# A change to a kernel

A Trainium2 kernel in raw Bass. Each change is traced through the code before it is run; then its result is given, and at the end why.

## The inputs

From the reference program:

~~~python
D_MODEL = 1024
BATCH = 1
SEQ = 512
DEPTH = 1
CHUNK = 64
N_PREV_CHUNKS = 8
BAND = (N_PREV_CHUNKS + 1) * CHUNK
HEAD_DIM = 64
H_A = 8
H_B = 4
V_DIM_B = 2 * HEAD_DIM
W_A = H_A * HEAD_DIM
QK_B = H_B * 2 * HEAD_DIM
W_B = H_B * V_DIM_B
REL_CLIP = 128
N_REL = 2 * REL_CLIP + 1
ROT_DIM = HEAD_DIM // 4
ROPE_THETA = 500000.0
D_FF = 4 * D_MODEL
Q_BLOCK = 128
LN_EPS = 1e-5
RMS_EPS = 1e-5
NEG_INF = -1e30
DEEPNORM_ALPHA = (2.0 * DEPTH) ** 0.25
DEEPNORM_BETA = (8.0 * DEPTH) ** -0.25
N_GATES = 2
IN_COLS = 3 * W_A + 2 * QK_B + W_B + N_GATES * D_MODEL
GDN_HEADS = 4
GDN_HEAD_DIM = 128
GDN_WIDTH = GDN_HEADS * GDN_HEAD_DIM
GDN_CONV = 4
GDN_CHUNK = 64
DIL_HEADS = 8
DIL_HEAD_DIM = 64
DIL_WIDTH = DIL_HEADS * DIL_HEAD_DIM
DIL_PATTERNS = ((128, 1), (512, 4), (2048, 16))
BAND_BLOCK = 128
MIX_WIDTH = GDN_WIDTH + DIL_WIDTH
IN_COLS_2 = 3 * GDN_WIDTH + GDN_WIDTH + 2 * GDN_HEADS + 3 * DIL_WIDTH
D_FF_2 = 2816
FFN_CONV = 3
EPS = 1e-6
_drawn_inputs = setup_inputs
def setup_inputs(seed=0):
    out = dict(first_inputs(seed))
    for name, value in second_inputs(seed + 1).items():
        if name != "x":
            out[name + "_2"] = value
    return out
def setup_inputs(seed=0):
    import zlib
    import numpy as np
    out = dict(_drawn_inputs(seed))
    spreads = {}
    factors = {'b_gate': 5.35,
     'rel_bias': 2.824,
     'lambda_q1': 64.0,
     'lambda_q2': 3.346,
     'lambda_k2': 5.142,
     'subln_g': 3.553,
     'norm1_w_2': 3.73,
     'gdn_norm_w_2': 6.157,
     'norm2_w_2': 10.81,
     'final_norm_w_2': 8.017}
    for name, (base, spread) in spreads.items():
        noise = np.random.default_rng([zlib.crc32(name.encode()), seed]).standard_normal(out[name].shape)
        drawn = base * np.exp(spread * noise) if base else spread * noise
        out[name] = __import__('jax').numpy.asarray(drawn.astype(out[name].dtype))
    for name, factor in factors.items():
        out[name] = (out[name] * factor).astype(out[name].dtype)
    return out
~~~

## The kernel

This version passes the check below. Parts that the changes do not touch are left out, as marked.

~~~python
import math
from contextlib import ExitStack
import numpy as np
import concourse.bass as bass
from concourse import mybir
F32 = mybir.dt.float32
F32R = mybir.dt.float32r
I32 = mybir.dt.int32
ALU = mybir.AluOpType
ACT = mybir.ActivationFunctionType
AX = mybir.AxisListType
S = 512
D = 1024
ALPHA = 2.0 ** 0.25
LAM_INIT = 0.8 - 0.6 * math.exp(-0.3 * 0)
NEG = -1e30
# ... lines 17 to 19 left out
for _name, _n in (("b_gate", 16), ("ln1_g", 8), ("ln1_b", 8), ("ln2_g", 8), ("ln2_b", 8), ("n1", 8), ("n2", 8),
                  ("nf", 8), ("conv", 48), ("fconv", 132), ("subln", 1), ("gdn", 1)):
    PCOLS[_name] = _at
    _at += _n
# ... lines 24 to 30 stand in the diff
    f = np.arange(128)[None, :]
    c = np.zeros((128, 5, 128), np.float32)
    c[:, C_ID] = p == f
# ... lines 34 to 37 left out
    c[:, C_MEAN] = 1.0 / D
    c[:, C_ONE] = 1.0
    c[:, C_DIAG] = np.where((f // 64) <= (p // 64), 0.0, NEG)
    g = np.zeros((128, N_G, 128), np.float32)
    same = (p // 64) == (f // 64)
    g[:, G_TRI] = same & (p <= f)
# ... lines 44 to 53 stand in the diff
    dist = p + 384 - j
    mult = ((dist >= 0) & (dist <= 128)).astype(np.float64)
    mult += (dist >= 0) & (dist % 4 == 0)
    mult += (dist >= 0) & (dist % 16 == 0)
    strips[:, 1] = np.where(mult > 0, np.log(np.maximum(mult, 1)), NEG)
    d = np.arange(128) % 64
    inv = (np.float32(500000.0) ** (-np.arange(0, 16, 2, dtype=np.float32) / np.float32(16))).astype(np.float32)
# ... lines 61 to 102 left out
def k_order(name):
    return (4, 5, 6, 7, 0, 1, 2, 3) if name == "w_o_2" else tuple(range(steps_of(name)))
# ... lines 105 to 111 stand in the diff
    st = {"loads": 0, "splits": 0, "lows": 0, "taken": 0, "done": 0}
    def do(*item):
        work.append(item)
# ... lines 115 to 266 left out
        later.append(lambda u=u: start(side, unit_a, u))
# ... lines 268 to 273 left out
        later.append(lambda n=n: do("rope", n))
        n = project("w_in", 12 + u, STEPS_B)
        do("ropein", n)
        later.append(lambda n=n: do("rope", n))
        n = project("w_in", 16 + u, STEPS_B)
        do("plain", n)
        later.append(lambda u=u: start(side, unit_b, u))
# ... lines 281 to 293 left out
        for half in (range(4), range(4, 8)):
# ... lines 295 to 339 left out
    for kind, i in FF1:
# ... lines 341 to 382 left out
    for t in range(18):
# ... lines 384 to 420 left out
        if t in (5, 11):
            later.append(lambda u=u: start(side, heads, u))
    run(side, 99)
# ... lines 424 to 459 stand in the diff
    run(side, 99)
    def gdn_scan():
        for c in range(8):
            if c > 0:
                do("scan1", c)
                yield
            do("scan2", c)
# ... lines 467 to 514 left out
    for kind, i in FF2:
# ... lines 516 to 550 left out
WORK = order_of_work()
RANK = {}
_counts = {}
for _item in WORK:
    _counts[_item[0]] = _counts.get(_item[0], 0) + 1
    RANK[_item] = _counts[_item[0]]
def at(*item):
    return RANK[item]
# ... lines 559 to 574 stand in the diff
        "convw": ("cw",), "baf": ("baf",), "baturn": ("ba",), "wba": ("wba_lo",), ("gates2", 0): ("bet", "absal"),
        ("gates2", 1): ("w1",), ("gates2", 3): ("gg",), ("gates2", 4): ("gs",), ("gates2", 5): ("kend_arg",),
# ... lines 577 to 598 left out
for _shared, _kinds in SHARED.items():
    _count = 0
    for _item in WORK:
        for _name in _kinds.get(_item, _kinds.get(_item[0], ())):
            _count += 1
            VALUES[(_name, *_item)] = _shared, _count
# ... lines 605 to 616 stand in the diff
        turn[ring] += 1
        bank[item] = b
        before[item] = holds.get(b)
        holds[b] = item
    for item in WORK:
        if item[0] == "ring":
            rings[item[1]] = item[2]
            turn[item[1]] = 0
        elif item == ("gates2", 4):
            place(("sums2",))
        elif item == ("rmsrows", 4):
# ... lines 628 to 634 stand in the diff
    return bank, before
BANK, BEFORE = place_banks()
# ... lines 637 to 650 left out
    r = SCORE_NO["score", u, i]
    return (22 if u < 8 else XF if u < 10 else 24) + r % 4
# ... lines 653 to 660 stand in the diff
GATE_HOMES = (41, 42, 43, 44, 45, 46, 47, 32, 33, 34, 35, 20, 21, 37, 38, 39)
STRIP_B, COS, SIN, ANG, TURN = 36, 37, 38, 39, 40
# ... lines 663 to 666 left out
KTM, VTM, QTM, GK, GQ = 0, 4, 8, 12, 16
CU, CT, BAF = 20, 23, 28
DEC, EG, LT, AT, GT = 32, 8, 24, 20, 32
# ... lines 670 to 687 left out
    def wait_ge(self, sem, value):
        if value > self.seen.get(sem.name, 0):
            self.e.wait_ge(sem, value)
            self.seen[sem.name] = value
# ... lines 692 to 698 left out
def build(nc, a, out):
    ctx = ExitStack()
    with ctx:
        def sb(name, shape, dt=F32):
# ... lines 703 to 711 left out
        CC = sb("CC", [128, 5, 128])
# ... lines 713 to 716 left out
        SG = Signals(nc, ctx)
        def sig(name, *item):
            shared, value = VALUES[(name, *item)]
            return SG[shared], value
        ident, perm, mean_m, ones, diagm = (CC[:, i, :] for i in (C_ID, C_PERM, C_MEAN, C_ONE, C_DIAG))
        x2_dram = a["x2_scratch"]
        def F(i):
            return Fm[:, i, :] if i < XF else Xf[:, i - XF, :]
        def R(i):
            return Rm[:, i, :] if i < 22 else Xr[:, i - 22, :]
        def G(i):
            return Xf[:, i, :]
        def bank(*item):
            return banks[BANK[item]][:, :]
        def small(name, first=0, n=1):
            return sm[:, SM[name] + first:SM[name] + first + n]
        def col(name, i=0):
            return par[:, PCOLS[name] + i:PCOLS[name] + i + 1]
        def cg(n):
            return F(CG + n // 4)[:, 128 * (n % 4):128 * (n % 4) + 128]
# ... lines 737 to 747 stand in the diff
        def gated_home(k):
            return 24 + 2 * k if k < 4 else 16 + 2 * (k - 4)
# ... lines 750 to 819 left out
        def let_go(item):
# ... lines 821 to 861 left out
            if kind == "decay1":
                return [sig("decayed", "decay2", *i), sig("eg", "decay2", *i)]
            if kind == "kk":
                return [sig("lt", "lower", *i)]
# ... lines 866 to 882 stand in the diff
                return [sig("state", *item)]
            if kind == "scano":
                return [sig("o", "scan2", *i)]
# ... lines 886 to 929 left out
        def level_home(h, n):
            return (EG if n % 2 else DEC) + h
        def level_made(h, n):
            return SG["level"], LEVELS.index((h, n)) + 1
# ... lines 934 to 941 left out
        def tensor_engine(e):
            w = Waits(e)
            def mm(o, l, r, first=True, last=True):
                return e.matmul(o, l, r, start=first, stop=last)
            def tr(o, x):
                return e.transpose(o, x, ident)
            def bank_free(*item):
                if BEFORE[item] is not None:
                    for s, v in let_go(BEFORE[item]):
                        w.wait_ge(s, v)
            for what, *i in WORK:
                if what == "mm":
# ... lines 954 to 962 left out
                    for part in parts_of(name, j, k):
                        w.wait_ge(*part)
# ... lines 965 to 984 left out
                elif what == "rope":
# ... lines 986 to 989 left out
                    mm(bank("rope", n), perm, F(rope_home(n))).then_inc(SG["permuted"], 1)
# ... lines 991 to 1025 left out
                elif what == "vtok":
                    u, j = i
                    t = j // 2
                    w.wait_ge(SG["pt"], at("turn", u, j))
# ... lines 1030 to 1044 left out
                elif what == "means":
# ... lines 1046 to 1048 left out
                    mm(bank("means", norm), mean_m, F(SUM1)).then_inc(SG["p_norm"], 1)
# ... lines 1050 to 1089 left out
                elif what == "betas":
# ... lines 1091 to 1095 left out
                    for part in parts_of("w_in_2", 0, k):
                        w.wait_ge(*part)
# ... lines 1098 to 1102 left out
                    mm(b, hi, xh, False, k == 7).then_inc(SG["betas"], 1)
# ... lines 1104 to 1127 left out
                elif what == "gates2" and i[0] == 4:
                    w.wait_ge(*sig("gg", "gates2", 3))
                    w.wait_ge(SG["cg"], 64)
# ... lines 1131 to 1135 left out
                elif what == "decay1":
                    h, = i
                    w.wait_ge(*sig("gt", "decay0", h))
                    bank_free("decay1", h)
                    mm(bank("decay1", h), ones, F(GT + h)).then_inc(SG["p_delta"], 1)
                elif what == "decay2":
# ... lines 1142 to 1206 stand in the diff
                        m = mm(bank("scan1", c)[part, s], F(GK + h)[:, tok], F(STATE + c % 2)[:, s])
                    m.then_inc(SG["p_delta"], 1)
# ... lines 1209 to 1216 stand in the diff
                        m = mm(bank("scan2", c)[:, s], F(KTM + h)[part, 128 * t:128 * t + 128], u[h])
                    m.then_inc(SG["p_delta"], 1)
                    w.wait_ge(*sig("qd", "lower", 3))
                    w.wait_ge(*sig("attn", "lower", 3))
                    bank_free("scano", c)
                    if c > 0:
# ... lines 1223 to 1229 stand in the diff
                    h, = i
                    w.wait_ge(*sig("rmsed_g", "rmsn", h))
                    bank_free("gated", h)
                    for _, s in tiles4():
                        m = tr(bank("gated", h)[:, s], F(VTM + h)[:, s])
                    m.then_inc(SG["gated_turned"], 1)
        def scalar_engine(e):
            w = Waits(e)
            def act(o, x, func=ACT.Copy, **kw):
                return e.activation(o, x, func, **kw)
# ... lines 1240 to 1242 left out
            for what, *i in WORK:
# ... lines 1244 to 1254 left out
                elif what == "plain":
# ... lines 1256 to 1259 left out
                    act(F(HOMES[u][j]), b, scale=0.125 if j == 0 else 1.0).then_inc(SG["plain"], 1)
                elif what == "ropein":
# ... lines 1262 to 1265 left out
                    act(F(HOMES[u][j]), b, scale=0.125 if j == 0 else 1.0).then_inc(SG["ropein"], 1)
# ... lines 1267 to 1274 left out
                elif what == "exp":
                    u, t = i
                    w.wait_ge(SG["neg"], at("exp", u, t))
                    for j in (2 * t, 2 * t + 1):
                        p = F(p_home(u, j))[:, 0:128 * (t + 1)]
                        act(p, p, ACT.Exp, bias=soft(u, "nm", j), accum_out=soft(u, "su", j)).then_inc(SG["exped"], 1)
                elif what == "turn":
                    u, j = i
                    n = 128 * (j // 2 + 1)
                    w.wait_ge(SG["turned"], at("turn", u, j))
# ... lines 1285 to 1287 left out
                    act(F(pt_home(u, j))[:, 0:n], bank("turn", u, j)[:, 0:n]).then_inc(SG["pt"], 1)
# ... lines 1289 to 1298 left out
                elif what == "lambda":
                    w.wait_ge(*sig("lam_sums", "lambda"))
                    act(small("lam", 2, 2), small("lam", 0, 2), ACT.Exp).then_inc(SG["a_small"], 1)
# ... lines 1302 to 1312 left out
                elif what == "feat":
                    u, = i
                    w.wait_ge(SG["feated"], at("feat", u))
                    act(R(16 + 2 * u).rearrange("p (r n) -> p r n", n=4), bank("feat", u).rearrange("p (n r) -> p r n", n=4),
                        scale=small("sub")).then_inc(SG["feat_hi"], 1)
                elif what == "gate":
# ... lines 1319 to 1321 left out
                    w.wait_ge(*sig("half", "halfgate"))
# ... lines 1323 to 1328 left out
                    act(F(GATE_HOMES[j]), b, ACT.Tanh, bias=small("half", j), scale=0.5).then_inc(SG["gate"], 1)
# ... lines 1330 to 1354 left out
                elif what == "affine":
# ... lines 1356 to 1358 left out
                    act(F(j), F(j), ACT.Identity, bias=col(b, j), scale=col(g, j)).then_inc(SG["affine"], 1)
# ... lines 1360 to 1373 left out
                elif what == "splitx2":
                    j, = i
                    w.wait_ge(SG["affine"], at("affine", 1, j))
                    act(R(2 * j), F(j), scale=col("n1", j)).then_inc(SG["x2_hi"], 1)
                elif what == "wba":
                    w.wait_ge(SG["cg"], 64)
# ... lines 1380 to 1390 left out
                elif what == "convin":
# ... lines 1392 to 1394 left out
                    if j >= 4:
                        w.wait_ge(SG["tokens_turned"], at("tokens2", j - 4))
                    act(F(CT + j % 4), F(CU + j % 3), scale=small("cw", 4 * CONVS[j] + 3)).then_inc(SG["tap3"], 1)
# ... lines 1398 to 1401 left out
                elif what == "tokens2":
                    j, = i
                    w.wait_ge(SG["tokens_turned"], at("tokens2", j))
# ... lines 1405 to 1411 left out
                    act(F((KTM if j < 4 else QTM - 4 if j < 8 else VTM - 8) + j), b).then_inc(SG["tokens"], 1)
                elif what == "factors":
# ... lines 1414 to 1416 left out
                    act(v, v, ACT.Sqrt, scale=1.0 if m == 0 else 1.0 / 128).then_inc(SG["a_small"], 1)
                elif what in ("turnk", "turnq"):
                    h, = i
                    w.wait_ge(SG["turned_k" if what == "turnk" else "turned_q"], at(what, h))
                    act(F((GK if what == "turnk" else GQ) + h), bank(what, h)).then_inc(SG["gk" if what == "turnk" else "gq"], 1)
                elif what == "gates2":
                    t, = i
                    if t == 0:
                        w.wait_ge(*sig("ba", "baturn"))
                        act(small("bet", 0, 16).rearrange("p (h t) -> p h t", h=4),
                            small("ba", 0, 32).rearrange("p (t c) -> p t c", t=4)[:, :, 0:4].rearrange("p t h -> p h t"),
                            ACT.Tanh, scale=0.5).then_inc(SG["a_small"], 1)
                        w.wait_ge(SG["consts"], 80)
                        act(small("ea", 0, 4), rowp[:, 256:260], ACT.Exp).then_inc(SG["a_small"], 1)
                    elif t == 1:
                        w.wait_ge(*sig("absal", "gates2", 0))
                        act(small("e1", 0, 16), small("e1", 0, 16), ACT.Exp, scale=-1.0).then_inc(SG["a_small"], 1)
# ... lines 1434 to 1436 left out
                    elif t == 5:
                        w.wait_ge(*sig("gs", "gates2", 4))
                        act(small("gam", 0, 16), small("gs", 0, 16), ACT.Exp).then_inc(SG["a_small"], 1)
                        act(small("gend", 0, 32), small("gs", 32, 32), ACT.Exp).then_inc(SG["a_small"], 1)
                        w.wait_ge(*sig("kend_arg", "gates2", 5))
                        act(small("kend", 0, 16), small("kend", 0, 16), ACT.Exp).then_inc(SG["a_small"], 1)
# ... lines 1443 to 1469 stand in the diff
                    w.wait_ge(*sig("os", "scan2", c))
                    for h, s in tiles4():
                        m = act(F(VTM + h)[part, 128 * t:128 * t + 128], bank("scano", c)[part, s])
                    m.then_inc(SG["a_delta"], 1)
                elif what == "sqg":
                    t, = i
                    w.wait_ge(*sig("o", "scan2", 2 * t + 1))
# ... lines 1477 to 1495 left out
                elif what == "splitx3":
                    j, = i
                    w.wait_ge(SG["mixed2"], at("mixed2", NTH["w_o_2", j]))
                    act(R(2 * j), F(X2 + j), scale=col("n2", j)).then_inc(SG["x3_hi"], 1)
                elif what == "conv3":
# ... lines 1501 to 1506 left out
                    act(F(C3 + r % 6), F(U3 + r % 3), scale=col("fconv", 3 * m + 2)).then_inc(SG["tap2"], 1)
# ... lines 1508 to 1516 left out
                elif what == "final":
                    m, = i
                    w.wait_ge(SG["down2"], at("down2", NTH["w_down_end", m]))
                    act(F(X2 + m), F(X2 + m), scale=col("nf", m)).then_inc(SG["final"], 1)
        def vector_engine(e):
            w = Waits(e)
            steps = [0]
            def tt(o, x, y, op):
                return e.tensor_tensor(o, x, y, op)
# ... lines 1526 to 1529 left out
            def stt(o, x, s, y, op0, op1):
                return e.scalar_tensor_tensor(out=o, in0=x, scalar=s, in1=y, op0=op0, op1=op1)
# ... lines 1532 to 1538 left out
            for what, *i in WORK:
                if what == "low":
# ... lines 1541 to 1544 left out
                    tt(lo, Wraw[:, n % RAW, 0:width], hi.bitcast(F32), ALU.subtract).then_inc(SG["w_lo"], 1)
                elif what == "xsplit":
                    j, = i
                    w.wait_ge(SG["x_hi"], at("xsplit", j))
                    tt(R(2 * j + 1), F(j), R(2 * j).bitcast(F32), ALU.subtract).then_inc(SG["x_lo"], 1)
# ... lines 1550 to 1724 left out
                elif what == "relu2":
# ... lines 1726 to 1733 left out
                    tt(lo, f, hi.bitcast(F32), ALU.subtract).then_inc(SG["hid_lo"], 1)
                elif what == "down":
# ... lines 1736 to 1738 left out
                    if g == 0:
                        w.wait_ge(SG["y_hi"], m + 1)
                        w.wait_ge(SG["y_lo"], m + 1)
                        stt(F(m), F(m), ALPHA, b, ALU.mult, ALU.add).then_inc(SG["down"], 1)
# ... lines 1743 to 1745 left out
                elif what == "splitx2":
                    j, = i
                    w.wait_ge(SG["x2_hi"], at("splitx2", j))
                    stt(R(2 * j + 1), F(j), col("n1", j), R(2 * j).bitcast(F32), ALU.mult, ALU.subtract).then_inc(SG["x2_lo"], 1)
                elif what == "wba":
                    w.wait_ge(*sig("wba_hi", "wba"))
                    tt(R(17)[:, 0:64], F(WBA)[:, 0:64], R(16)[:, 0:64].bitcast(F32), ALU.subtract).then_inc(SG["v_small"], 1)
# ... lines 1753 to 1775 left out
                elif what == "convlast":
# ... lines 1777 to 1779 left out
                    stt(c, F(CU + j % 3), 1.0, c, ALU.add, ALU.mult).then_inc(SG["convlast"], 1)
# ... lines 1781 to 1789 left out
                elif what == "scaled":
# ... lines 1791 to 1794 left out
                    stt(F(HOMES[u][j]), b, 0.125 if j == 0 else 1.0, F(R1), ALU.mult, ALU.mult).then_inc(SG["scaled"], 1)
# ... lines 1796 to 1801 left out
                elif what in ("normk", "normq"):
# ... lines 1803 to 1805 left out
                    w.wait_ge(SG["tokens"], at("tokens2", h if key else 4 + h))
# ... lines 1807 to 1809 left out
                elif what == "gates2":
                    t, = i
                    bet, al, e1, w1, gg, tmp1 = (small(x, 0, 16) for x in ("bet", "al", "e1", "w1", "gg", "tmp1"))
                    gs, ngc, kend = small("gs", 0, 64), small("ngc", 0, 16), small("kend", 0, 16)
                    if t == 0:
# ... lines 1815 to 1822 left out
                        stt(e1, al, -1.0, al, ALU.mult, ALU.max).then_inc(SG["v_small"], 1)
# ... lines 1824 to 1844 left out
                    elif t == 5:
                        w.wait_ge(*sig("gs", "gates2", 4))
                        own(ts(ngc, gs[:, 0:16], -1.0, ALU.mult))
                        tt(kend, gs[:, 16:32], ngc, ALU.add).then_inc(SG["v_small"], 1)
# ... lines 1849 to 1852 left out
                elif what == "decay0":
                    h, = i
                    w.wait_ge(*sig("gg", "gates2", 3))
                    w.wait_ge(SG["cg"], 64)
                    tt(by_tile(F(GT + h)), every_tile(cg(G_TRI)), each_column(small("gg", 4 * h, 4)), ALU.mult).then_inc(SG["v_delta"], 1)
                elif what == "decay2":
# ... lines 1859 to 1901 stand in the diff
                    for h, s in tiles4():
                        m = tt(F(UU + c % 2)[part, s], F(VTM + h)[part, 128 * t:128 * t + 128], bank("scan1", c)[part, s],
                               ALU.subtract)
                    m.then_inc(SG["v_delta"], 1)
                elif what == "scan2":
                    c, = i
                    w.wait_ge(*sig("kus", "scan2", c))
                    w.wait_ge(*sig("gend", "gates2", 5))
                    if c == 0:
                        e.tensor_copy(F(STATE + 1), bank("scan2", c)).then_inc(SG["v_delta"], 1)
                    else:
                        w.wait_ge(*sig("state", "scan2", c - 1))
                        w.wait_ge(*sig("os", "scan2", c - 1))
# ... lines 1915 to 1917 left out
                        m.then_inc(SG["v_delta"], 1)
# ... lines 1919 to 1928 left out
                elif what == "silu":
# ... lines 1930 to 1933 left out
                    stt(z, b, 0.5, F(R1), ALU.mult, ALU.mult).then_inc(SG["zin"], 1)
                    w.wait_ge(SG["ztanh"], at("silu", h))
                    stt(z, F(ZZ[h % 2]), 1.0, z, ALU.add, ALU.mult).then_inc(SG["zs"], 1)
                elif what == "gated":
# ... lines 1938 to 1941 left out
                    stt(z, bank("gated", h), col("gdn"), z, ALU.mult, ALU.mult).then_inc(SG["gatedz"], 1)
                elif what == "gatedlow":
                    h, = i
                    w.wait_ge(SG["gated_hi"], at("gated", h))
                    tt(R(gated_home(h) + 1), F(Z[h]), R(gated_home(h)).bitcast(F32), ALU.subtract).then_inc(SG["gated_lo"], 1)
# ... lines 1947 to 1952 left out
                elif what == "splitx3":
                    j, = i
                    w.wait_ge(SG["x3_hi"], at("splitx3", j))
                    stt(R(2 * j + 1), F(X2 + j), col("n2", j), R(2 * j).bitcast(F32), ALU.mult, ALU.subtract).then_inc(SG["x3_lo"], 1)
# ... lines 1957 to 1974 left out
                elif what == "gated2":
# ... lines 1976 to 1979 left out
                    tt(lo, F(C3 + g % 6), hi.bitcast(F32), ALU.subtract).then_inc(SG["hid2_lo"], 1)
# ... lines 1981 to 1996 left out
        def pool_engine(e):
            w = Waits(e)
# ... lines 1999 to 2005 stand in the diff
                    w.wait_ge(SG["consts"], 80)
                    for m in range(2):
# ... lines 2008 to 2035 left out
                elif what == "lower":
                    h, = i
                    w.wait_ge(*sig("lt", "lower", h))
# ... lines 2039 to 2056 stand in the diff
                    w.wait_ge(SG["silu"], at("gated2", j))
                    w.wait_ge(SG["taps3"], 2 * (g + 2))
                    tt(F(C3 + g % 6), F(C3 + g % 6), F(C3 + (g + 1) % 6), ALU.mult).then_inc(SG["hidden2"], 1)
# ... lines 2060 to 2064 left out
        def sync_engine(e):
# ... lines 2066 to 2068 left out
            for what, *i in WORK:
# ... lines 2070 to 2108 left out
                elif what == "reload":
                    w.wait_ge(SG["spilled"], 16 * 8)
                    w.wait_ge(*sig("os", "scan2", 7))
                    for j in range(8):
                        dma(SG[f"x_landed{j}"], F(X2 + j), x2_dram[128 * j:128 * j + 128, :])
                elif what == "store":
                    j, = i
                    if j in (2, 5):
                        w.wait_ge(SG["out_p"], (2, 5).index(j) + 1)
# ... lines 2118 to 2124 left out
        def _(e):
            sync_engine(e)
        @block.scalar
        def _(e):
            scalar_engine(e)
        @block.vector
        def _(e):
            vector_engine(e)
        @block.gpsimd
        def _(e):
            pool_engine(e)
        @block.tensor
        def _(e):
# ... lines 2138 to 2148 left out
def kernel(**inputs):
# ... lines 2150 to 2153 left out
    cc, cg, strips, freq = shape_constants()
# ... lines 2155 to 2187 left out
~~~

## The check

Each version is built for the chip and then run in the instruction-level simulator with its race detector on. The run must end, and the outputs must be finite and agree with the reference within bounds. A version can fail by a data race, a semaphore race, a deadlock, NaN or inf, wrong values, a read of memory that it has not written, or a refusal by the build. The simulator fills memory that was never written with NaN and refuses most reads of bytes that still belong to an earlier tile.

## Change 1, to the kernel above

~~~diff
--- before.py
+++ after.py
@@ -24,7 +24,7 @@
 NP = _at
 NROW = 4 * 64 + 8
 C_ID, C_PERM, C_MEAN, C_ONE, C_DIAG = range(5)
-G_TRI, G_BLK, G_H0, G_H1, G_INC, G_LEV = range(6)
+G_TRI, G_BLK, G_H0, G_H1, G_INC, G_ID, G_LEV = range(7)
 N_G = G_LEV + 6
 def shape_constants():
     p = np.arange(128)[:, None]
@@ -44,10 +44,12 @@
     g[:, G_BLK] = same
     g[:, G_H0] = p < 64
     g[:, G_H1] = p >= 64
-    g[:, G_INC] = np.where(same & (p <= f), 0.0, NEG)
+    i, j = p % 64, np.arange(64)[None, :]
+    g[:, G_INC, :64] = np.where(i <= j, 0.0, NEG)
+    g[:, G_ID, :64] = i == j
     for n in range(6):
         s = 1 << n
-        g[:, G_LEV + n] = ((p // (2 * s)) == (f // (2 * s))) & ((p % (2 * s)) < s) & ((f % (2 * s)) >= s)
+        g[:, G_LEV + n, :64] = ((i // (2 * s)) == (j // (2 * s))) & ((i % (2 * s)) < s) & ((j % (2 * s)) >= s)
     strips = np.zeros((128, 2, 512), np.float32)
     j = np.arange(512)[None, :]
     strips[:, 0, 384:] = c[:, C_DIAG]
@@ -105,7 +107,7 @@
 STEPS_A, STEPS_B, STEPS_GATE = 1, 2, 2
 STEPS_UNIT = (2, 1, 1, 2, 1, 1)
 STEPS_DECAYS = (2, 3, 3)
-STEPS_INVERSE = (9, 8)
+STEPS_INVERSE = (6, 6)
 STEPS_SCAN = (8, 8)
 def order_of_work():
     work, side, later = [], [], []
@@ -424,36 +426,33 @@
     later.append(lambda: do("vturn", 10))
     def gdn_decays():
         for i in range(8):
-            for kind, h in (("decay1", i), ("decay2", i - 1), ("lower", i - 2), ("level1", i - 4), ("inv0", i - 4)):
+            for kind, h in (("decay1", i), ("decay2", i - 1), ("lower", i - 2), ("level1", i - 4)):
                 if 0 <= h < 4:
                     do(kind, h)
+            if i in (5, 7):
+                do("inv0", (5, 7).index(i))
             yield
     def gdn_inverse():
-        rounds = []
         for n in range(1, 6):
-            rounds += [("inva", n), ("invb", n)] + [("invc", n)] * (n < 5)
-        for kind, *n in rounds:
-            for h in range(4):
-                do(kind, h, *n)
+            for p in range(2):
+                do("inva", p, n)
+            if n < 5:
+                do("decayk", n - 1)
             yield
-        for h in range(3):
-            do("solve", h)
-        yield
-        for h in range(4):
-            do("solvek", h)
-            do("solved", h)
-            do("ke", h)
-            if h == 1:
-                do("solve", 3)
-                yield
-        yield
+            for p in range(2):
+                do("invb", p, n)
+            yield
+        for p in range(2):
+            do("solve", p)
+            do("solvek", p)
+            do("solved", p)
+            yield
     do("ring", "D", (6, 7))
     side.append(gdn_decays())
     for j in range(3):
         project(*qkv_2(11, j), STEPS_DECAYS[j], 4, ("scaled", 11, j), between.get(18 + j, ()))
     run(side, 99)
-    do("ring", "S", (2, 3, 6))
-    do("ring", "T", (4, 5, 7))
+    do("ring", "I", (2, 3, 4, 5, 6, 7))
     side.append(gdn_inverse())
     for h in range(2):
         project("w_in_2", 12 + h, STEPS_INVERSE[h], then=("silu", h))
@@ -559,16 +558,16 @@
 SHARED = {
     "p_delta": {
         "decay1": ("decay_rows",), "decay2": ("kk", "kq"), "inv0": ("inv0",), "inva": ("inva",), "invb": ("invb",),
-        "invc": ("invc",), "solve": ("solved_v",), "solvek": ("solved_k",),
+        "solve": ("solved_v",), "solvek": ("solved_k",),
         "scan1": ("wks",), "scan2": ("kus", "os"),
     },
     "v_delta": {
         "decay0": ("gt",), "decay2": ("decayed",), "lower": ("lt", "attn", "qd"),
-        "invb": ("xt",), "solve": ("gkt",), "ke": ("ke",), "scan1": ("u",),
+        "invb": ("x_0", "x_1"), "decayk": ("gkt", "ke"), "solved": ("wk_0", "wk_1"), "scan1": ("u",),
         "scan2": ("state",),
     },
     "a_delta": {
-        "decay2": ("dec", "eg"), "inv0": ("x0",), "inva": ("n1",), "invc": ("xc",), "solved": ("uv", "wk"), "scan2": ("o",),
+        "decay2": ("dec", "eg"), "inv0": ("x0_0", "x0_1"), "inva": ("n1_0", "n1_1"), "solved": ("uv_0", "uv_1"), "scan2": ("o",),
     },
     "v_small": {
         "rest": ("angle",), "lambda": ("lam_sums",), "subln": ("sub",), "halfgate": ("half",),
@@ -605,12 +604,13 @@
 RING_OF = {"panel": "P", "panelb": "P", "score": "S", "babank": "S", "baturn": "S", "vturn": "T", "turn": "T",
            "rope": "T", "feat": "T", "obank": "O", "vtok": "O", "means": "O", "lnrows": "O", "rmsrows": "O",
            "lnstat": "X", "rmsstat": "X", "tokens2": "U", "turnk": "U", "turnq": "U", "decay1": "D", "kk": "S",
-           "kq": "T", "inv0": "T", "inva": "S", "invb": "T", "invc": "S", "solve": "S", "solvek": "T",
+           "kq": "T", "inv0": "D", "inva": "I", "invb": "I", "solve": "I", "solvek": "I",
            "scan1": "C", "scan2": "C", "scano": "Q", "gated": "T", "sums2": "S", "rowcopy": "X", "idle": "S"}
 SECOND = {"decay2": ("kk", "kq"), "scan2": ("scano",)}
+PAIRED = ("inv0", "inva", "invb", "solve", "solvek")
 def place_banks():
     rings, bank, before, holds = {"X": (5,), "Q": (7,), "U": (7,)}, {}, {}, {}
-    turn = dict.fromkeys("PSTOXQUCD", 0)
+    turn = dict.fromkeys("PSTOXQUCDI", 0)
     def place(item):
         ring = RING_OF[item[0]]
         b = rings[ring][turn[ring] % len(rings[ring])]
@@ -628,7 +628,10 @@
             place(item)
             place(("rowcopy", 4))
         else:
-            if item[0] in RING_OF:
+            if item[0] in PAIRED:
+                for h in (2 * item[1], 2 * item[1] + 1):
+                    place((item[0], h, *item[2:]))
+            elif item[0] in RING_OF:
                 place(item)
             for name in SECOND.get(item[0], ()):
                 place((name, *item[1:]))
@@ -653,8 +656,12 @@
 def pt_home(u, i):
     r = TURN_NO["turn", u, i]
     return ((26, 27, 28, 48) if u < 8 else (XF + 4, XF + 5, XF + 6, XF + 7) if u < 10 else (32, 33, 34, XF + 10))[r % 4]
-LEVELS = [(x[1], n) for x in WORK for n in
-          ((0,) if x[0] == "lower" else (1,) if x[0] == "level1" else (x[2] + 1,) if x[0] == "inva" and x[2] < 5 else ())]
+LEVELS = []
+for _item in WORK:
+    if _item[0] in ("lower", "level1"):
+        LEVELS.append((_item[1], 0 if _item[0] == "lower" else 1))
+    if _item[0] == "inva" and _item[2] < 5:
+        LEVELS += [(2 * _item[1], _item[2] + 1), (2 * _item[1] + 1, _item[2] + 1)]
 def unit_of(n):
     return UNIT_OF[n]
 UNIT_OF = {panel_of(u, j): (u, j) for u in range(12) for j in range(3)}
@@ -737,11 +744,20 @@
         def by_tile(ap):
             return ap.rearrange("p (t f) -> p t f", t=4)
         def every_tile(ap):
-            return ap.unsqueeze(1).broadcast_to([128, 4, 128])
+            return ap.unsqueeze(1).broadcast_to([128, 4, ap.shape[-1]])
         def each_column(ap):
             return ap.unsqueeze(2).broadcast_to([128, 4, 128])
         def tiles4():
             return [(i, slice(128 * i, 128 * i + 128)) for i in range(4)]
+        def square(t):
+            return slice(64 * t, 64 * t + 64)
+        def half(r):
+            return slice(64 * r, 64 * r + 64)
+        def squares(p):
+            return [(2 * p + m, t, m ^ r) for r in range(2) for t in range(4) for m in range(2)]
+        def inverse(h):
+            return G(3 * h + 1)
+        XT, XN = slice(0, 256), slice(256, 512)
         def soft(u, name, i, n=1):
             c = 48 * (u % 2) + 8 * ("mx", "nm", "su", "rs", "cf").index(name) + i
             return small("soft", c, n)
@@ -866,17 +882,15 @@
             if kind == "kq":
                 return [sig("attn", "lower", *i)]
             if kind == "inv0":
-                return [sig("x0", *item)]
+                return [sig(f"x0_{i[0] % 2}", kind, i[0] // 2)]
             if kind == "inva":
-                return [sig("n1", *item)]
+                return [sig(f"n1_{i[0] % 2}", kind, i[0] // 2, i[1])]
             if kind == "invb":
-                return [sig("xt", *item)]
-            if kind == "invc":
-                return [sig("xc", *item)]
+                return [sig(f"x_{i[0] % 2}", kind, i[0] // 2, i[1])]
             if kind == "solve":
-                return [sig("uv", "solved", *i)]
+                return [sig(f"uv_{i[0] % 2}", "solved", i[0] // 2)]
             if kind == "solvek":
-                return [sig("wk", "solved", *i)]
+                return [sig(f"wk_{i[0] % 2}", "solved", i[0] // 2)]
             if kind == "scan1":
                 return [sig("u", *item)]
             if kind == "scan2":
@@ -1142,65 +1156,76 @@
                     h, = i
                     w.wait_ge(SG["gk"], at("turnk", h))
                     bank_free("kk", h)
-                    for _, s in tiles4():
-                        m = mm(bank("kk", h)[:, s], F(GK + h)[:, s], F(GK + h)[:, s])
+                    for c in range(8):
+                        tok = slice(64 * c, 64 * c + 64)
+                        m = mm(bank("kk", h)[half(c % 2), square(c // 2)], F(GK + h)[:, tok], F(GK + h)[:, tok])
                     m.then_inc(SG["p_delta"], 1)
                     w.wait_ge(SG["gq"], at("turnq", h))
                     bank_free("kq", h)
-                    for _, s in tiles4():
-                        m = mm(bank("kq", h)[:, s], F(GK + h)[:, s], F(GQ + h)[:, s])
+                    for c in range(8):
+                        tok = slice(64 * c, 64 * c + 64)
+                        m = mm(bank("kq", h)[half(c % 2), square(c // 2)], F(GK + h)[:, tok], F(GQ + h)[:, tok])
                     m.then_inc(SG["p_delta"], 1)
                 elif what == "inv0":
-                    h, = i
-                    w.wait_ge(SG["xt_first"], at("lower", h))
-                    bank_free("inv0", h)
-                    for _, s in tiles4():
-                        m = tr(bank("inv0", h)[:, s], G(3 * h + 1)[:, s])
+                    p, = i
+                    for h in (2 * p, 2 * p + 1):
+                        w.wait_ge(SG["xt_first"], at("lower", h))
+                        bank_free("inv0", h)
+                    for h, t, r in squares(p):
+                        m = mm(bank("inv0", h)[half(r), square(t)], inverse(h)[half(r), square(t)], ident[half(r), half(r)])
                     m.then_inc(SG["p_delta"], 1)
                 elif what == "inva":
-                    h, n = i
-                    w.wait_ge(*level_made(h, n))
-                    if n == 1:
-                        w.wait_ge(*sig("x0", "inv0", h))
-                    else:
-                        w.wait_ge(*sig("xc", "invc", h, n - 1))
-                    bank_free("inva", h, n)
-                    for _, s in tiles4():
-                        m = mm(bank("inva", h, n)[:, s], F(level_home(h, n))[:, s], G(3 * h)[:, s])
+                    p, n = i
+                    for m in range(2):
+                        h = 2 * p + m
+                        w.wait_ge(*level_made(h, n))
+                        if n == 1:
+                            w.wait_ge(*sig(f"x0_{m}", "inv0", p))
+                        else:
+                            w.wait_ge(*sig(f"x_{m}", "invb", p, n - 1))
+                        bank_free("inva", h, n)
+                    for h, t, r in squares(p):
+                        m = mm(bank("inva", h, n)[half(r), square(t)], F(level_home(h, n))[half(r), square(t)],
+                               inverse(h)[half(r), XN][:, square(t)])
                     m.then_inc(SG["p_delta"], 1)
                 elif what == "invb":
-                    h, n = i
-                    w.wait_ge(*sig("n1", "inva", h, n))
-                    bank_free("invb", h, n)
-                    for _, s in tiles4():
-                        m = mm(bank("invb", h, n)[:, s], G(3 * h + 2)[:, s], G(3 * h + 1)[:, s])
-                    m.then_inc(SG["p_delta"], 1)
-                elif what == "invc":
-                    h, n = i
-                    w.wait_ge(*sig("xt", "invb", h, n))
-                    bank_free("invc", h, n)
-                    for _, s in tiles4():
-                        m = tr(bank("invc", h, n)[:, s], G(3 * h + 1)[:, s])
+                    p, n = i
+                    for m in range(2):
+                        w.wait_ge(*sig(f"n1_{m}", "inva", p, n))
+                        bank_free("invb", 2 * p + m, n)
+                    for h, t, r in squares(p):
+                        m = mm(bank("invb", h, n)[half(r), square(t)], G(3 * h + 2)[half(r), square(t)],
+                               inverse(h)[half(r), square(t)])
+                    if n < 5:
+                        for h, t, r in squares(p):
+                            m = mm(bank("invb", h, n)[half(r), XN][:, square(t)], inverse(h)[half(r), square(t)],
+                                   G(3 * h + 2)[half(r), square(t)])
                     m.then_inc(SG["p_delta"], 1)
                 elif what == "solve":
-                    h, = i
-                    w.wait_ge(*sig("xt", "invb", h, 5))
-                    w.wait_ge(SG["tokens"], at("tokens2", 8 + h))
-                    bank_free("solve", h)
-                    for _, s in tiles4():
-                        m = mm(bank("solve", h)[:, s], G(3 * h + 1)[:, s], F(VTM + h)[:, s])
+                    p, = i
+                    for m in range(2):
+                        h = 2 * p + m
+                        w.wait_ge(*sig(f"x_{m}", "invb", p, 5))
+                        w.wait_ge(SG["tokens"], at("tokens2", 8 + h))
+                        bank_free("solve", h)
+                    for h, t, r in squares(p):
+                        tile = slice(128 * t, 128 * t + 128)
+                        m = mm(bank("solve", h)[half(r), tile], inverse(h)[half(r), square(t)], F(VTM + h)[half(r), tile])
                     m.then_inc(SG["p_delta"], 1)
                 elif what == "solvek":
-                    h, = i
-                    w.wait_ge(*sig("gkt", "solve", h))
-                    bank_free("solvek", h)
-                    for _, s in tiles4():
-                        m = mm(bank("solvek", h)[:, s], G(3 * h)[:, s], G(3 * h + 1)[:, s])
+                    p, = i
+                    for h in (2 * p, 2 * p + 1):
+                        w.wait_ge(*sig("gkt", "decayk", h))
+                        bank_free("solvek", h)
+                    for h, t, r in squares(p):
+                        tok = slice(128 * t + 64 * r, 128 * t + 64 * r + 64)
+                        m = mm(bank("solvek", h)[:, tok], G(3 * h)[half(r), 128 * t:128 * t + 128],
+                               inverse(h)[half(r), square(t)])
                     m.then_inc(SG["p_delta"], 1)
                 elif what == "scan1":
                     c, = i
                     part, tok = slice(64 * (c % 2), 64 * (c % 2) + 64), slice(64 * c, 64 * c + 64)
-                    w.wait_ge(*sig("wk", "solved", 3))
+                    w.wait_ge(*sig("wk_1", "solved", 1))
                     w.wait_ge(*sig("state", "scan2", c - 1))
                     bank_free("scan1", c)
                     for h, s in tiles4():
@@ -1209,8 +1234,8 @@
                 elif what == "scan2":
                     c, = i
                     t, part, tok = c // 2, slice(64 * (c % 2), 64 * (c % 2) + 64), slice(64 * c, 64 * c + 64)
-                    w.wait_ge(*(sig("uv", "solved", 3) if c == 0 else sig("u", "scan1", c)))
-                    w.wait_ge(*sig("ke", "ke", 3))
+                    w.wait_ge(*(sig("uv_1", "solved", 1) if c == 0 else sig("u", "scan1", c)))
+                    w.wait_ge(*sig("ke", "decayk", 3))
                     u = [F(VTM + h)[part, 0:128] if c == 0 else F(UU + c % 2)[part, s] for h, s in tiles4()]
                     bank_free("scan2", c)
                     for h, s in tiles4():
@@ -1223,7 +1248,7 @@
                         for h, s in tiles4():
                             mm(bank("scano", c)[part, s], F(GQ + h)[:, tok], F(STATE + c % 2)[:, s], h == 0, False)
                     for h, s in tiles4():
-                        m = mm(bank("scano", c)[part, s], F(AT + h)[part, tok], u[h],
+                        m = mm(bank("scano", c)[part, s], F(AT + h)[part, square(t)], u[h],
                                c == 0 and h == 0, h == 3)
                     m.then_inc(SG["p_delta"], 1)
                 elif what == "gated":
@@ -1443,27 +1468,24 @@
                 elif what == "decay2":
                     h, = i
                     w.wait_ge(*sig("decayed", "decay2", h))
-                    act(F(DEC + h), F(DEC + h), ACT.Exp).then_inc(SG["a_delta"], 1)
+                    act(F(DEC + h)[:, 0:256], F(DEC + h)[:, 0:256], ACT.Exp).then_inc(SG["a_delta"], 1)
                     w.wait_ge(SG["turned_q"], at("turnq", h))
                     act(F(EG + h), bank("decay1", h), ACT.Exp).then_inc(SG["a_delta"], 1)
                 elif what == "inv0":
-                    h, = i
-                    w.wait_ge(*sig("inv0", "inv0", h))
-                    act(G(3 * h), bank("inv0", h)).then_inc(SG["a_delta"], 1)
+                    p, = i
+                    w.wait_ge(*sig("inv0", "inv0", p))
+                    for h in (2 * p, 2 * p + 1):
+                        act(inverse(h)[:, XN], bank("inv0", h)[:, 0:256]).then_inc(SG["a_delta"], 1)
                 elif what == "inva":
-                    h, n = i
-                    w.wait_ge(*sig("inva", "inva", h, n))
-                    act(G(3 * h + 2), bank("inva", h, n), scale=-1.0).then_inc(SG["a_delta"], 1)
-                elif what == "invc":
-                    h, n = i
-                    w.wait_ge(*sig("invc", "invc", h, n))
-                    act(G(3 * h), bank("invc", h, n)).then_inc(SG["a_delta"], 1)
+                    p, n = i
+                    w.wait_ge(*sig("inva", "inva", p, n))
+                    for h in (2 * p, 2 * p + 1):
+                        act(G(3 * h + 2)[:, 0:256], bank("inva", h, n)[:, 0:256], scale=-1.0).then_inc(SG["a_delta"], 1)
                 elif what == "solved":
-                    h, = i
-                    w.wait_ge(*sig("solved_v", "solve", h))
-                    act(F(VTM + h), bank("solve", h)).then_inc(SG["a_delta"], 1)
-                    w.wait_ge(*sig("solved_k", "solvek", h))
-                    act(F(GK + h), bank("solvek", h)).then_inc(SG["a_delta"], 1)
+                    p, = i
+                    w.wait_ge(*sig("solved_v", "solve", p))
+                    for h in (2 * p, 2 * p + 1):
+                        act(F(VTM + h), bank("solve", h)).then_inc(SG["a_delta"], 1)
                 elif what == "scan2":
                     c, = i
                     t, part = c // 2, slice(64 * (c % 2), 64 * (c % 2) + 64)
@@ -1859,43 +1881,55 @@
                     h, = i
                     w.wait_ge(*sig("decay_rows", "decay1", h))
                     rb = bank("decay1", h)
-                    for t, s in tiles4():
-                        m = stt(F(DEC + h)[:, s], rb[:, s], small("ngc", 4 * h + t), cg(G_INC), ALU.add, ALU.add)
+                    for c in range(8):
+                        t, part = c // 2, half(c % 2)
+                        m = stt(F(DEC + h)[part, square(t)], rb[part, 64 * c:64 * c + 64], small("ngc", 4 * h + t)[part, :],
+                                cg(G_INC)[part, 0:64], ALU.add, ALU.add)
                     m.then_inc(SG["v_delta"], 1)
                 elif what == "lower":
                     h, = i
                     w.wait_ge(*sig("kk", "decay2", h))
                     w.wait_ge(*sig("dec", "decay2", h))
                     w.wait_ge(SG["tokens_turned"], at("tokens2", 11))
-                    for t, s in tiles4():
+                    for t in range(4):
+                        s = square(t)
                         m = stt(F(LT + h)[:, s], bank("kk", h)[:, s], small("bet", 4 * h + t), F(DEC + h)[:, s], ALU.mult, ALU.mult)
                     m.then_inc(SG["v_delta"], 1)
                     w.wait_ge(*sig("kq", "decay2", h))
-                    for t, s in tiles4():
+                    for t in range(4):
+                        s = square(t)
                         m = stt(F(AT + h)[:, s], bank("kq", h)[:, s], small("bet", 4 * h + t), F(DEC + h)[:, s], ALU.mult, ALU.mult)
                     m.then_inc(SG["v_delta"], 1)
                     w.wait_ge(*sig("eg", "decay2", h))
                     tt(F(GQ + h), F(GQ + h), F(EG + h), ALU.mult).then_inc(SG["v_delta"], 1)
                 elif what == "invb":
-                    h, n = i
-                    w.wait_ge(*sig("invb", "invb", h, n))
-                    tt(G(3 * h + 1), G(3 * h + 1), bank("invb", h, n), ALU.add).then_inc(SG["v_delta"], 1)
-                elif what == "solve":
+                    p, n = i
+                    w.wait_ge(*sig("invb", "invb", p, n))
+                    if n == 1:
+                        for m in range(2):
+                            w.wait_ge(*sig(f"x0_{m}", "inv0", p))
+                    for h in (2 * p, 2 * p + 1):
+                        x = inverse(h) if n < 5 else inverse(h)[:, XT]
+                        b = bank("invb", h, n) if n < 5 else bank("invb", h, n)[:, XT]
+                        tt(x, x, b, ALU.add).then_inc(SG["v_delta"], 1)
+                elif what == "decayk":
                     h, = i
+                    k = by_tile(F(KTM + h))
                     w.wait_ge(*sig("gam", "gates2", 5))
                     w.wait_ge(SG["turned_k"], at("turnk", h))
-                    k = by_tile(F(KTM + h))
                     tt(by_tile(G(3 * h)), k, each_column(small("gam", 4 * h, 4)), ALU.mult).then_inc(SG["v_delta"], 1)
-                elif what == "ke":
-                    h, = i
-                    k = by_tile(F(KTM + h))
                     w.wait_ge(*sig("kend", "gates2", 6))
-                    w.wait_ge(*sig("gkt", "solve", h))
+                    w.wait_ge(*sig("gkt", "decayk", h))
                     tt(k, k, each_column(small("kend", 4 * h, 4)), ALU.mult).then_inc(SG["v_delta"], 1)
+                elif what == "solved":
+                    p, = i
+                    w.wait_ge(*sig("solved_k", "solvek", p))
+                    for h in (2 * p, 2 * p + 1):
+                        e.tensor_copy(F(GK + h), bank("solvek", h)).then_inc(SG["v_delta"], 1)
                 elif what == "scan1":
                     c, = i
                     t, part = c // 2, slice(64 * (c % 2), 64 * (c % 2) + 64)
-                    w.wait_ge(*sig("uv", "solved", 3))
+                    w.wait_ge(*sig("uv_1", "solved", 1))
                     w.wait_ge(*sig("wks", "scan1", c))
                     if c >= 3:
                         w.wait_ge(*sig("os", "scan2", c - 2))
@@ -1999,7 +2033,8 @@
             def tt(o, x, y, op):
                 return e.tensor_tensor(o, x, y, op)
             def level(h, n):
-                tt(by_tile(F(level_home(h, n))), by_tile(F(LT + h)), every_tile(cg(G_LEV + n)), ALU.mult).then_inc(SG["level"], 1)
+                tt(by_tile(F(level_home(h, n))[:, 0:256]), by_tile(F(LT + h)[:, 0:256]), every_tile(cg(G_LEV + n)[:, 0:64]),
+                   ALU.mult).then_inc(SG["level"], 1)
             for what, *i in WORK:
                 if what == "strip":
                     u, = i
@@ -2039,18 +2074,20 @@
                     w.wait_ge(*sig("attn", "lower", h))
                     level(h, 0)
                     w.wait_ge(*level_made(h, 0))
-                    tt(by_tile(G(3 * h + 1)), every_tile(ident), by_tile(F(level_home(h, 0))), ALU.subtract).then_inc(SG["xt_first"], 1)
+                    tt(by_tile(inverse(h)[:, XT]), every_tile(cg(G_ID)[:, 0:64]), by_tile(F(level_home(h, 0))[:, 0:256]),
+                       ALU.subtract).then_inc(SG["xt_first"], 1)
                 elif what == "level1":
                     h, = i
                     w.wait_ge(*sig("qd", "lower", h))
                     level(h, 1)
                 elif what == "inva" and i[1] < 5:
-                    h, n = i
-                    if n == 1:
-                        w.wait_ge(SG["xt_first"], at("lower", h))
-                    else:
-                        w.wait_ge(*sig("inva", "inva", h, n - 1))
-                    level(h, n + 1)
+                    p, n = i
+                    for h in (2 * p, 2 * p + 1):
+                        if n == 1:
+                            w.wait_ge(SG["xt_first"], at("lower", h))
+                        else:
+                            w.wait_ge(*sig("inva", "inva", p, n - 1))
+                        level(h, n + 1)
                 elif what == "gated2":
                     j, = i
                     g = RANK["conv3", j] - 1
~~~

### Trace

1. Hunks in order.
- Constants: G_ID is added. G_LEV goes 5→6 and N_G 11→12. G_INC, G_ID and the level masks use columns 0:64 only.
- Order: STEPS_INVERSE becomes (6,6). inv0, inva, invb, solve, solvek and solved become head pairs. invc and ke go, decayk comes, and ring "I" covers banks 2..7.
- SHARED: per-head names in v_delta and a_delta, one count per pair in p_delta.
- Banks: PAIRED places two banks per item, and inv0 moves to ring D.
- LEVELS is rebuilt per pair. Helpers square, half, squares, inverse, XT, XN are added, and let_go names change.
- PE: kk, kq and the inverse work on 64x64 squares; scan2 reads AT by square.
- ScalarE, VectorE and Pool: narrower operands. The GK copy moves from ScalarE to VectorE.

2. Does the mask growth overrun its home? `cg(n)` is `F(CG + n // 4)`. Before, the last block was 5+5=10, in tile CG+2. Now it is 6+5=11, still in CG+2, columns 384:512. Three tiles suffice. The waits stay at `SG["cg"], 64`, four DMAs; wba waits for the same 64 before F(WBA), consistent with three mask tiles plus one. The load lines are left out. If the last width were a literal 384 columns, block 11 would be unwritten, but no printed line shows that.

3. Masks: `i, j = p % 64, np.arange(64)` have shapes (128,1) and (1,64), so each assignment fits [128,64]. j is reassigned before strips use it. G_TRI, G_BLK, G_H0 and G_H1 stay full width.

4. DEC: c=0 writes [0:64, 0:64] from rb columns 0:64. c=3 writes [64:128, 64:128] from columns 192:256. c=7 writes [64:128, 192:256] from 448:512. Together they fill 0:256 on 128 partitions, which is what the Exp reads. The rb slice, the `ngc` scalar and the mask all start at `part`, so the two SBUF inputs (pointer scalar and mask) share a quadrant. rb is the only PSUM tensor, as the Trainium skill's PSUM page requires.

5. kk: c=0 writes [0:64, 0:64] and c=1 writes [64:128, 0:64], each with K=128 and M=64. All eight squares are written, and lower reads exactly 0:256. Each matmul is its own start/stop group, so a later first flag clearing written bits destroys no pending sum. AT [part, square(t)] in scan2 is chunk c's [64 keys, 64 queries]. Its partitions equal those of `u[h]`. The old block diagonal carried the same numbers.

6. Decay order: i=5 does lower 3, level1 1, then inv0 0; i=7 does level1 3, then inv0 1. inv0(1) needs xt_first of heads 2 and 3, whose lowers ran at i=4 and i=5. Ring D gives decay1 0..3 banks 6,7,6,7 or the reverse, and inv0(0) follows decay1 2 and 3. Their let_go is decayed and eg of decay2 2 and 3, at i=3 and i=4. inv0(1) follows inv0(0) and waits x0_0 and x0_1. All of these come earlier, so there is no cycle.

7. Algebra. inv0 gives XT^T through a 64x64 diagonal block of ident, stored at 256:512. inva gives level^T X, negated into G(3h+2). The first half of invb is G(3h+2)^T XT = -XT·L·XT. Its second half is XT^T·G(3h+2) = -X·L^T·X, the transpose of the first. VectorE adds both in one 512-wide add. Both halves use the old XT, because that add waits for the p_delta increment of the last matmul. For n=5 only XT is written, and `b = ...[:, XT]` reads only that. solve gives XT^T V; solvek gives [128, 64] at 128t+64r. Both shapes fit.

8. Counts. p_delta rises once per pair item. ScalarE increments twice for inv0 and inva and twice for solved, matching x0_0/x0_1, n1_0/n1_1 and uv_0/uv_1. VectorE increments twice per invb, twice per decayk (gkt then ke) and twice per solved. Each of these counters rises from one engine in its own WORK order. let_go maps head h to name h%2 and item h//2, the order of the `for h` loops.

9. Ring I. inva(0,1) takes 2,3; inva(1,1) 4,5; invb(0,1) 6,7; invb(1,1) 2,3 after n1 of pair 0. Forty placements precede solve, and 40 mod 6 = 4, so solve(0) has 6,7; solvek(0) 2,3; solve(1) 4,5; solvek(1) 6,7 after uv of pair 0. solved(0) precedes it in WORK. The dropped S and T ring settings leave older sets; lines 467 to 514 may set them again, and BEFORE follows banks whichever set holds.

10. Can two row tiles of the PE meet in one bank? squares(0) starts (0,t0,r0),(1,t0,r1): separate banks. At the turn come (0,3,0),(1,3,1),(0,0,1),(1,0,0). Head 0 meets row tile 1 only after another row-tile-1 matmul. (1,0,0) likewise starts behind (0,0,1), which had to follow (1,3,1) on its own rows. inva, invb, inv0 and solve also write different quadrants by r. solvek writes all quadrants from both row tiles, so it relies wholly on this spacing. The PSUM page of the Trainium skill records collisions for different row tiles in one bank × quadrant at once. Matmuls start in program order and equal N keeps the streams apart, so no overlap is found, though this is the thinnest margin.

11. G(3h) is now written by decayk rather than by ScalarE. Are old unit 8 and 9 reads over? VectorE's lower h already waited for kk, issued on PE after those units; TensorE completes matmuls in order. inva now reads XN, not G(3h), so decayk(0) between inva and invb hurts nothing. solvek waits for gkt. KTM is overwritten after gkt's own wait and after turned_k. Its kend comes from gates2 6, whose place is left out; the decays already read ngc from gates2 5.

12. Inverse tile hazards. Pool writes XT, ScalarE writes XN, VectorE updates both. VectorE waits x0_m at n=1, and PE waited xt_first in inv0 before signalling. PE waits x_0 and x_1 before the next inva. ScalarE rewrites G(3h+2) only after inva(p,n+1), behind invb(p,n) on the PE.

13. Levels. LEVELS gives pair order (2p, n+1),(2p+1, n+1), as the Pool loop does. Level 2 overwrites DEC after xt_first, whose completion covers Pool's read of level 0. Level 3 overwrites EG after PE inva(p,1). Level 5 waits for inva(p,3). Every level tile is written on 0:256, the range PE reads.

14. Solved. ScalarE writes VTM after solve of both heads. VectorE writes GK after solvek; kk and kq read GK long before. scan1 on PE waits wk_1 at solved 1, the last of four. VectorE scan1 waits uv_1. scan2 waits ke of decayk 3, placed at n=4.

15. Steps: 10 yields in the rounds plus 2 for the solves equal 6+6. No printed line still uses xc, xt, wk or uv under its old name; whether an omitted one does, or rebinds `half` or `square` inside an engine function, cannot be seen.

16. Weighing: no fault follows from the printed lines. The riskiest new access is solvek's writes of one bank from both row tiles, closed by the `m ^ r` order of `squares`. Next is the in-place 512-wide update, closed by `sig("invb", "invb", p, n)`. What remains is hidden in the mask load and omitted names. The forecast is that the version passes.

Verdict before the run: it passes the check (chance of passing: 83 in 100).

### Result

The version failed with a data race.

~~~text
PsumBankConflict: PSUM bank conflict (core 0): PE WRITE(bank2) and the earlier PE WRITE(bank2) both use PSUM bank 2, partitions 0-31, and nothing orders them: the earlier instruction is PE instruction #4702 and engine PE is only synchronized with PE instructions through #4660. PSUM collision: two Tensor Engine matmuls from different row tiles (stationary operands at SBUF partitions 0 and 64, tiling mode 64x128) write the same PSUM bank quadrant (partitions 0-127 and 0-127) without ordering. The PE array runs different row tiles of one tiling mode concurrently; on trn2 this is NRT error 1004 (PSUM_COLLISION) at 4 or more fp32 columns per matmul and silently wrong sums at 1-2 columns.
Prior Instruction I-11441 :  PE Matmult out=[dt.float32@bank2_set+384:[[512, 128], [1, 64]]] in=[dt.float32@Xf_set+704:[[6144, 64], [1, 64]], dt.float32@Xf_set+384:[[6144, 64], [1, 128]]] start_tensor_calc=True stop_tensor_calc=True tile_size=(64, 128) tile_position=(0, 0) 
Current Instruction I-11443 :  PE Matmult out=[dt.float32@bank2_set+64:[[512, 128], [1, 64]]] in=[dt.float32@Xf_set+393728:[[6144, 64], [1, 64]], dt.float32@Xf_set+393216:[[6144, 64], [1, 128]]] start_tensor_calc=True stop_tensor_calc=True tile_size=(64, 128) tile_position=(64, 0) 
~~~

## Trying a fix

Step 10 isolated this access and wrongly trusted the spacing of `squares`: prior output +384 is head 0, t=3, r=0; current +64 is t=0, r=1, both in bank 2 of `solvek`. Program order is no guard. A repair must separate the row tiles; one bank per r, holding both heads, needs no added wait.

~~~diff
--- before.py
+++ after.py
@@ -1219,6 +1219,5 @@
                         bank_free("solvek", h)
                     for h, t, r in squares(p):
-                        tok = slice(128 * t + 64 * r, 128 * t + 64 * r + 64)
-                        m = mm(bank("solvek", h)[:, tok], G(3 * h)[half(r), 128 * t:128 * t + 128],
+                        m = mm(bank("solvek", 2 * p + r)[:, square(4 * (h % 2) + t)], G(3 * h)[half(r), 128 * t:128 * t + 128],
                                inverse(h)[half(r), square(t)])
                     m.then_inc(SG["p_delta"], 1)
@@ -1925,6 +1924,9 @@
                     p, = i
                     w.wait_ge(*sig("solved_k", "solvek", p))
-                    for h in (2 * p, 2 * p + 1):
-                        e.tensor_copy(F(GK + h), bank("solvek", h)).then_inc(SG["v_delta"], 1)
+                    for r in range(2):
+                        for m in range(2):
+                            copied = e.tensor_copy(by_tile(F(GK + 2 * p + m))[:, :, half(r)],
+                                                   by_tile(bank("solvek", 2 * p + r)[:, 256 * m:256 * m + 256]))
+                        copied.then_inc(SG["v_delta"], 1)
                 elif what == "scan1":
                     c, = i
~~~

Every `solvek` bank now receives one row tile only: eight 64-column outputs fill its 512 columns. VectorE puts them back in token order and still increments twice per pair; wk_0 now follows both reads of the first bank, wk_1 both of the second, so `let_go` stays true. The other paired products write separate quadrants by r. The new risk is the strided copy; a fault in the later scan, hidden so far, weighs more. A pass is likely. Chance of passing: 87 in 100.

The patched version passed the check.

The run confirms that the patched version passes the check; it was not run on a chip. The patch cures the fault: each `solvek` bank now takes one row tile, with no added wait. It gives up the whole-tile copy, since four strided copies per pair replace two, and the first bank of a pair is released only after both heads' copies from it. The head pairing stays whole. No other printed place needs mending.

## Why change 1 failed

The deciding rule is in the message and in the page that step 10 names: matmuls from different row tiles may not write one quadrant of one bank at the same time, and software must order them. Before change 1, `solvek` read `G(3 * h)[:, s]`, all 128 rows, so it had one row tile. The hazard is a chip one, error 1004 at 64 columns. Whether this spacing really collides on a chip was not tried.

The trace in hindsight. Step 10 reached the exact place and closed it wrongly. It saw that solvek "relies wholly on this spacing", then took "Matmuls start in program order and equal N keeps the streams apart" as an ordering.

The Trainium skill's TensorE page bears out the start order but not the separation: different row tiles run concurrently, with starts about 4 ns apart. The loop `for h, t, r in squares(p)` in `solvek` contains no `wait_ge`, which showed the unordered pair before any run. The interposed (1,3,1) orders row tile 1 only with itself and says nothing about row tile 0.

Step 16 then said that no fault follows from the printed lines and named the `m ^ r` order as the closing line, although it orders nothing across row tiles at the turn between the passes. The bank count in step 9 was right.

To carry over. When matmuls contract over fewer rows than the array has and so use different row tiles, list for each PSUM bank and quadrant which row tiles write it. If two of one tiling mode do, demand that a semaphore wait or an explicit drain orders them, or give them separate banks or quadrants, and do not accept issue order or timing.
